# A change to a kernel

A Trainium2 kernel in Tile. Each change is traced through the code before it is run; then its result is given, and at the end why.

## The inputs

From the reference program:

~~~python
D_MODEL = 1024
BATCH = 1
SEQ = 512
DEPTH = 2
DEC_BATCH = 1
DEC_SEQ = 32
PAST_LEN = 256
CHUNK = 64
Q_BLOCK = 128
MIX_WIDTH = D_MODEL
FOX_HEADS = 8
FOX_HEAD_DIM = MIX_WIDTH // 2 // FOX_HEADS
FOX_WIDTH = FOX_HEADS * FOX_HEAD_DIM
MLA_HEADS = 4
MLA_NOPE_DIM = 128
MLA_ROPE_DIM = 64
MLA_V_DIM = MIX_WIDTH // 2 // MLA_HEADS
MLA_WIDTH = MLA_HEADS * MLA_V_DIM
MLA_Q_RANK = 256
MLA_KV_RANK = 128
ROPE_THETA = 10000.0
N_MEM = 256
X_HEADS = 4
X_HEAD_DIM = D_MODEL // X_HEADS
D_FF = 4 * D_MODEL
EPS = 1e-6
FORGET_BIAS = 2.0
IN_SPLITS = [FOX_WIDTH, 2 * FOX_WIDTH, 3 * FOX_WIDTH, 3 * FOX_WIDTH + FOX_HEADS,
             3 * FOX_WIDTH + FOX_HEADS + MLA_Q_RANK,
             3 * FOX_WIDTH + FOX_HEADS + MLA_Q_RANK + MLA_KV_RANK]
IN_COLS = 3 * FOX_WIDTH + FOX_HEADS + MLA_Q_RANK + MLA_KV_RANK + MLA_ROPE_DIM
kernel_name = "hybrid_fox_mla_streaming_encoder_step"
~~~

The reference program's inputs, by name, type and shape:

~~~text
x_prompt: float32 [1, 512, 1024]
x_sample: float32 [1, 32, 1024]
mem_prompt: float32 [1, 256, 1024]
cache_fox_k: float32 [2, 1, 256, 8, 64]
cache_fox_v: float32 [2, 1, 256, 8, 64]
cache_fox_logf: float32 [2, 1, 256, 8]
cache_mla_ckv: float32 [2, 1, 256, 128]
cache_mla_krope: float32 [2, 1, 256, 64]
cache_mem_k: float32 [2, 1, 256, 4, 256]
cache_mem_v: float32 [2, 1, 256, 4, 256]
norm_mix: float32 [2, 1024]
w_in: float32 [2, 1024, 1992]
b_forget: float32 [2, 8]
mla_q_norm: float32 [2, 256]
w_uq: float32 [2, 256, 768]
mla_kv_norm: float32 [2, 128]
w_ukv: float32 [2, 128, 1024]
w_out: float32 [2, 1024, 1024]
norm_cross: float32 [2, 1024]
norm_mem: float32 [2, 1024]
w_xq: float32 [2, 1024, 1024]
w_mk: float32 [2, 1024, 1024]
w_mv: float32 [2, 1024, 1024]
w_xo: float32 [2, 1024, 1024]
norm_mlp: float32 [2, 1024]
w_up: float32 [2, 1024, 4096]
w_down: float32 [2, 4096, 1024]
norm_final: float32 [1024]
~~~

## The kernel

This version passes the check below. Parts that the changes do not touch are left out, as marked.

~~~python
from contextlib import ExitStack
import numpy as np
import concourse.bass as bass
import concourse.tile as tile
from concourse import mybir
F32 = mybir.dt.float32
F32R = mybir.dt.float32r
BF16 = mybir.dt.bfloat16
AF = mybir.ActivationFunctionType
ALU = mybir.AluOpType
AX = mybir.AxisListType
L = 2
D = 1024
NP = 512
NS = 32
NT = NP + NS
PAST = 256
HALF = NT // 2
NK = NT + PAST
EPS = 1e-6
NEG = -1e30
KT = D // 128
NMEM = 256
DFF = 4 * D
G_MIX, G_CROSS, G_MEM, G_MLP, G_FIN = 0, 16, 32, 48, 64
G_Q, G_KV, G_BF = 72, 76, 78
C_KA, C_KC, C_QA, C_QC, C_LO, C_SIGN = 0, 1, 9, 10, 18, 19
C_COLS = 20
GATE = slice(64, 96)
def halves(ap):
    return ap.rearrange("p (a b) -> p a b", a=2)
class Program:
    def __init__(self, ctx, tc, io):
        self.ctx, self.tc, self.nc, self.io = ctx, tc, tc.nc, io
        self.order = []
        self.raw = {}
        self.split = {}
        self.n_loaded = 0
        self.n_split = 0
    def setup(self):
        ctx, tc, nc, io = self.ctx, self.tc, self.nc, self.io
        PS = bass.MemoryType.PSUM
        one = ctx.enter_context(tc.tile_pool(name="one", bufs=1))
        self.wraw = ctx.enter_context(tc.tile_pool(name="wraw", bufs=2))
        self.wsp = ctx.enter_context(tc.tile_pool(name="wsp", bufs=3))
        self.tp = ctx.enter_context(tc.tile_pool(name="tp", bufs=5))
        self.rp = ctx.enter_context(tc.tile_pool(name="rp", bufs=2))
        self.pp = ctx.enter_context(tc.tile_pool(name="pp", bufs=4))
        self.sm = ctx.enter_context(tc.tile_pool(name="sm", bufs=12))
        self.ps_d = ctx.enter_context(tc.tile_pool(name="ps_d", bufs=2, space=PS))
        self.ps_s = ctx.enter_context(tc.tile_pool(name="ps_s", bufs=2, space=PS))
        self.ps_t = ctx.enter_context(tc.tile_pool(name="ps_t", bufs=2, space=PS))
        self.X = one.tile([128, KT, NT], F32, name="X")
        self.Ah = one.tile([128, KT, NT], F32R, name="Ah")
        self.Al = one.tile([128, KT, NT], F32R, name="Al")
        self.Bh = one.tile([128, KT, NT], F32R, name="Bh")
        self.Bl = one.tile([128, KT, NT], F32R, name="Bl")
        self.Rm = one.tile([128, NMEM], F32, name="Rm")
        self.ident = one.tile([128, 128], F32, name="ident")
        self.identb = one.tile([128, 128], BF16, name="identb")
        self.mask = one.tile([128, 288], BF16, name="mask")
        self.ones = one.tile([128, 128], F32, name="ones")
        self.g = one.tile([128, 80], F32, name="g")
        self.c = one.tile([128, C_COLS], F32, name="c")
        self.eps = one.tile([128, 2], F32, name="eps")
    def pool(self, name, side):
        ctx = ExitStack()
        p = ctx.enter_context(self.tc.tile_pool(name=name, bufs=1, side=side, reuse_waits="tile"))
        return ctx, p
    def open_mixers(self, l):
        self.fox_ctx, p = self.pool(f"fox{l}", "left")
        self.fox_pool = p
        self.K1, self.K2, self.Q1, self.Q2 = [[p.tile([128, NP], F32R, name=f"{n}{h}") for h in range(2)]
                                              for n in ("K1", "K2", "Q1", "Q2")]
        self.Ks = [p.tile([128, NK - NP], F32, name=f"Ks{h}") for h in range(2)]
        self.Qs = [p.tile([128, NS], F32, name=f"Qs{h}") for h in range(2)]
        self.CC = p.tile([128, NK], F32, name="CC")
        self.mla_ctx, p = self.pool(f"mla{l}", "right")
        self.mla_pool = p
        self.Kn = [p.tile([128, NK], F32, name=f"Kn{h}") for h in range(2)]
        self.qn = [p.tile([128, NT], F32, name=f"qn{h}") for h in range(2)]
        self.Qr1, self.Qr2 = [[p.tile([128, NP], F32R, name=f"{n}{h}") for h in range(2)] for n in ("Qr1", "Qr2")]
        self.qrs = p.tile([128, NS], F32, name="qrs")
        self.KR1 = p.tile([128, NP], F32R, name="KR1")
        self.KRs = p.tile([128, NK - NP], F32, name="KRs")
    def open_mem(self, l):
        self.mla_ctx.close()
        self.mem_ctx, p = self.pool(f"mem{l}", "right")
        self.KMh, self.KMl = [p.tile([128, 8, NMEM], F32R, name=n) for n in ("KMh", "KMl")]
        self.VMh, self.VMl = [p.tile([128, 2, D], F32R, name=n) for n in ("VMh", "VMl")]
    def open_cross(self, l):
        self.fox_ctx.close()
        self.cross_ctx, self.cross_pool = self.pool(f"cross{l}", "left")
    def close_cross(self):
        self.cross_ctx.close()
        self.mem_ctx.close()
    def load_x(self, k):
        self.nc.sync.dma_start(out=self.X[:, k], in_=self.io["xT"][k])
# ... lines 99 to 111 left out
    def late_loads(self):
        nc, io = self.nc, self.io
        for k in range(4, KT):
            self.load_x(k)
        nc.sync.dma_start(out=self.ident, in_=io["ident"])
        nc.sync.dma_start(out=self.c, in_=io["onehots"])
        self.mask_f = self.t_tile("maskf")
        nc.sync.dma_start(out=self.mask_f[:, :288], in_=io["masks"])
    def late_constants(self):
        nc = self.nc
        nc.gpsimd.tensor_copy(self.mask, self.mask_f[:, :288])
        nc.gpsimd.tensor_copy(self.identb, self.ident)
    def load_weights(self, upto):
        while self.n_loaded <= min(upto, len(self.order) - 1):
            i = self.n_loaded
            ap, pieces, _ = self.order[i]
            n = sum(pieces)
            t = self.wraw.tile([128, 1024], F32, tag="raw", name="raw")
            self.nc.sync.dma_start(out=t[:, :n], in_=ap)
            self.raw[i] = t
            self.n_loaded += 1
    def split_piece(self, i, j):
# ... lines 134 to 140 left out
        if spare:
            h, lo = self.K1[j], self.K2[j]
        else:
            h = self.wsp.tile([128, 512], F32R, tag="wh", name="wh")
            lo = self.wsp.tile([128, 512], F32R, tag="wl", name="wl")
        r = self.raw[i][:, off:off + n]
        nc.scalar.copy(h[:, :n], r)
        nc.vector.tensor_tensor(lo[:, :n], r, h[:, :n].bitcast(F32), ALU.subtract)
        out[j] = (h, lo)
        if None not in out:
            self.raw.pop(i)
            self.n_split += 1
            self.load_weights(self.n_split + 1)
    def split_weights(self, upto, part=None):
        upto = min(upto, len(self.order) - 1)
        while self.n_split <= upto:
            i = self.n_split
            for j in range(len(self.order[i][1])):
                if part is not None and i == upto and j >= part:
                    return
                self.split_piece(i, j)
    def add_weights(self, ap, pieces, spare=False):
        self.order.append((ap, pieces, spare))
        return len(self.order) - 1
    def mm3(self, outs, wh, wl, ah, al, cols, start, stop):
        nc = self.nc
        trio = ((wl, ah), (wh, ah), (wh, al))
        for n, (w, a) in enumerate(trio):
            for o, (c0, c1) in zip(outs, cols):
                nc.tensor.matmul(o, w, a[:, c0:c1], start=start and n == 0, stop=stop and n == 2)
    def dense(self, ap, m, ah, al, evac, ntok=NT, kt=KT, ahead=1, spare=False, turns=False):
        per = 512 // m if m == 128 else kt // 2
        idx = self.add_weights(ap, [per * m] * (kt // per), spare)
        cols = [(0, HALF), (HALF, NT)] if ntok == NT else [(0, ntok)]
        st = {}
        def step(k, part=range(2)):
            if k == 0 and part[0] == 0:
                if ahead:
                    self.split_weights(idx)
                st["w"] = self.split[idx]
                if spare:
                    st["ps"] = [self.ps_t.tile([128, 512], F32, tag="pt", name="pds") for _ in range(2)]
                else:
                    st["ps"] = self.ps_d.tile([128, 2, 512], F32, tag="d", name="pd")
            if ahead and k in (1, 4):
                self.split_weights(idx + 1, 1 if k == 1 else None)
            h, lo = st["w"][k // per]
            o = (k % per) * m
            outs = [(st["ps"][j][:m] if spare else st["ps"][:m, j])[:, :c1 - c0] for j, (c0, c1) in enumerate(cols)
                    if j in part]
            self.mm3(outs, h[:, o:o + m], lo[:, o:o + m], ah(k), al(k), [c for j, c in enumerate(cols) if j in part],
                     k == 0, k == kt - 1)
            if k == kt - 1 and part[-1] == 1:
                self.split.pop(idx)
        if turns:
            steps = []
            for j in range(2):
                steps += [(0.35, lambda k=k, j=j: step(k, [j])) for k in range(kt)]
                steps += [(0, lambda j=j: evac(j, st["ps"]))]
            return steps
        cost = 0.7 if ntok == NT else 0.33
        return [(cost, lambda k=k: step(k)) for k in range(kt)] + [(0, lambda: evac(st["ps"]))]
    def rsqrt(self, out, acc, scale, eps_col, eps, cols=((0, HALF), (HALF, NT))):
        nc = self.nc
        parts = []
        for c0, c1 in cols:
            ps = self.ps_s.tile([128, 512], F32, tag="s", name="pn")
            nc.tensor.matmul(ps[:, :c1 - c0], self.ones, acc[:, c0:c1], start=True, stop=True)
            parts.append((ps[:, :c1 - c0], slice(c0, c1)))
        n = cols[-1][1]
        l = self.t_tile("lt")
        for ps, c in parts:
            nc.scalar.activation(l[:, c], ps, AF.Ln, bias=self.eps[:, eps_col:eps_col + 1], scale=scale)
        nc.scalar.activation(out[:, :n], l[:, :n], AF.Exp, scale=-0.5)
        for ps, c in parts:
            nc.vector.scalar_tensor_tensor(l[:, c], ps, eps / scale, out[:, c], ALU.add, ALU.mult)
        nc.vector.scalar_tensor_tensor(l[:, :n], l[:, :n], -0.5 * scale, out[:, :n], ALU.mult, ALU.mult)
        nc.vector.scalar_tensor_tensor(out[:, :n], l[:, :n], 1.5, out[:, :n], ALU.add, ALU.mult)
    def split_x(self, k, goff):
        nc = self.nc
        g = self.g[:, goff + k:goff + k + 1]
        x = self.X[:, k]
        nc.scalar.activation(self.Ah[:, k], x, AF.Copy, scale=g)
        nc.vector.scalar_tensor_tensor(self.Al[:, k], x, g, self.Ah[:, k].bitcast(F32), ALU.mult, ALU.subtract)
    def prep(self, k, goff):
        self.split_x(k, goff)
        self.square(k)
    def square(self, k):
        nc = self.nc
        x = self.X[:, k]
        if k == 0:
            self.acc = self.rp.tile([128, NT], F32, tag="acc", name="acc", bufs=1)
            nc.scalar.activation(self.acc, x, AF.Square)
        else:
            sq = self.tp.tile([128, NT], F32, tag="t", name="sq")
            nc.scalar.activation(sq, x, AF.Square)
            nc.gpsimd.tensor_tensor(self.acc, self.acc, sq, ALU.add)
    def norm(self):
        self.R = self.rp.tile([128, NT], F32, tag="r", name="R")
        self.rsqrt(self.R, self.acc, 1.0 / D, 0, EPS)
    def softmax(self, ps, rows, n, P):
        nc = self.nc
        nm = self.sm.tile([128, 1], F32, tag="nm", name="nm")
        nc.vector.tensor_reduce(nm[:rows], ps[:rows, :n], AX.X, ALU.max, negate=True)
        ss = self.sm.tile([128, 1], F32, tag="ss", name="ss")
        nc.scalar.activation(P[:rows, :n], ps[:rows, :n], AF.Exp, bias=nm[:rows], accum_out=ss[:rows])
        return P, rows, n, ss
    def scale(self, P, rows, n, ss):
        nc = self.nc
        ri = self.sm.tile([128, 1], F32, tag="ri", name="ri")
        nc.vector.reciprocal(ri[:rows], ss[:rows])
        nc.vector.tensor_scalar(P[:rows, :n], P[:rows, :n], ri[:rows], None, ALU.mult)
        return P
    def p_tile(self):
        return self.pp.tile([128, 512], F32, tag="p", name="P")
    def put_mixed(self, kt, cols, ps, rows=slice(0, 128)):
        nc = self.nc
        nc.scalar.copy(self.Bh[rows, kt, cols], ps)
        nc.vector.tensor_tensor(self.Bl[rows, kt, cols], ps, self.Bh[rows, kt, cols].bitcast(F32), ALU.subtract)
    def transposed(self, P, i, PT):
        nc = self.nc
        pt = self.ps_t.tile([128, 4, 128], F32, tag="pt", name="pt")
        for j in range(i + 1):
            nc.tensor.transpose(pt[:, j], P[:, j * 128:(j + 1) * 128], self.ident)
        n = min(i + 1, 3)
        nc.scalar.copy(PT[:, 0:n, i * 128:(i + 1) * 128], pt[:, 0:n])
        if i == 3:
            nc.vector.tensor_copy(PT[:, 1, 0:128], pt[:, 3])
    def pv_blocks(self, PT):
        for j in range(4):
            yield j, (PT[:, 1, 0:128] if j == 3 else PT[:, j, j * 128:512])
    def sample_transposed(self, P, rows):
        nc = self.nc
        pt = self.ps_t.tile([128, 4, 128], F32, tag="pt", name="pts")
        PTs = self.pp.tile([128, 192], F32, tag="pts", name="PTs", bufs=1)
# ... lines 276 to 282 left out
    def fox(self, l, pair, F):
        nc = self.nc
        st = {}
        units = []
        for hh in range(2):
            for i in range(4):
                def first(hh=hh, i=i):
                    n = (i + 1) * 128
                    ps = self.ps_s.tile([128, 512], F32, tag="s", name="S")
                    w = max(n, 256)
                    for m, (q, k, r) in enumerate(((self.Q1, self.K1, 96), (self.Q2, self.K2, 128))):
                        nc.tensor.matmul(ps[:, :w], q[hh][:r, i * 128:n], k[hh][:r, :w], start=m == 0, stop=False)
                    nc.tensor.matmul(ps[:, i * 128:n], self.identb, self.mask[:, 0:128], start=False, stop=True)
                    st[hh, i] = self.softmax(ps, 128, n, self.p_tile())
                def mid(hh=hh, i=i):
                    st[hh, i] = self.scale(*st[hh, i])
                def second(hh=hh, i=i):
                    if i == 0:
                        st["PT", hh] = self.fox_pool.tile([128, 3, 512], F32, tag="PT", name="PT", bufs=2)
                    self.transposed(st.pop((hh, i)), i, st["PT", hh])
                units.append([first, mid, second, []])
        def last():
            pv = self.ps_t.tile([128, 512], F32, tag="pt", name="pv")
            blocks = [list(self.pv_blocks(st["PT", hh])) for hh in range(2)]
            for j in range(4):
                for hh in range(2):
                    nc.tensor.matmul(pv[64 * hh:64 * hh + 64, j * 128:512], F["v"][:, j, 64 * hh:64 * hh + 64],
                                     blocks[hh][j][1], start=j == 0, stop=j == 3)
            self.put_mixed(pair, slice(0, 512), pv)
        units[-1][3] = [last]
        def sfirst():
            ps = self.ps_s.tile([128, 512], F32, tag="s", name="Ss")
            for hh in range(2):
                nc.tensor.matmul(ps[32 * hh:32 * hh + 32, :288], self.Qs[hh][:96], self.Ks[hh][:96],
                                 start=True, stop=False, skip_group_check=True)
            nc.tensor.matmul(ps[:64, :32], self.identb[:64, :64], self.mask[:64, 256:288],
                             start=False, stop=True, skip_group_check=True)
            st["s"] = self.softmax(ps, 64, 288, self.p_tile())
        def smid():
            st["s"] = self.scale(*st["s"])
        def ssecond():
            st["sT"] = self.sample_transposed(st.pop("s"), 64)
        def slast():
            o = self.ps_t.tile([128, 4, 128], F32, tag="pt", name="os")[:, 0, :32]
            for b in range(3):
                r = 32 if b == 0 else 128
                for hh in range(2):
                    nc.tensor.matmul(o[64 * hh:64 * hh + 64], F["v"][:r, 4 + b, 64 * hh:64 * hh + 64],
                                     st["sT"][:r, b, 32 * hh:32 * hh + 32], start=b == 0, stop=b == 2)
            self.put_mixed(pair, slice(NP, NT), o)
        units.append([sfirst, smid, ssecond, [slast]])
        return units
    def mla(self, l, pair, F):
        nc = self.nc
        st = {}
        units = []
        for hh in range(2):
            for i in range(4):
                def first(hh=hh, i=i):
                    n = (i + 1) * 128
                    w = max(n, 256)
                    ps = self.ps_s.tile([128, 512], F32, tag="s", name="S")
                    for m, (q, r) in enumerate(((self.Qr1, 128), (self.Qr2, 64))):
                        nc.tensor.matmul(ps[:, :w], q[hh][:r, i * 128:n], self.KR1[:r, :w], start=m == 0, stop=False)
                    nc.tensor.matmul(ps[:, :n], self.qn[hh][:, i * 128:n], self.Kn[hh][:, :n], start=False, stop=False)
                    nc.tensor.matmul(ps[:, i * 128:n], self.identb, self.mask[:, 128:256], start=False, stop=True)
                    st[hh, i] = self.softmax(ps, 128, n, self.p_tile())
                def mid(hh=hh, i=i):
                    st[hh, i] = self.scale(*st[hh, i])
                def second(hh=hh, i=i):
                    if i == 0:
                        st["PT", hh] = self.fox_pool.tile([128, 3, 512], F32, tag="PT", name="PT", bufs=2)
                    self.transposed(st.pop((hh, i)), i, st["PT", hh])
                def last(hh=hh):
                    pv = self.ps_t.tile([128, 512], F32, tag="pt", name="pv")
                    for j, rhs in self.pv_blocks(st["PT", hh]):
                        nc.tensor.matmul(pv[:, j * 128:512], F["v"][hh][:, j], rhs, start=j == 0, stop=j == 3)
                    self.put_mixed(4 + 2 * pair + hh, slice(0, 512), pv)
                units.append([first, mid, second, [last] if i == 3 else []])
        def sfirst():
            ps = self.ps_s.tile([128, 512], F32, tag="s", name="Ss")
            for hh in range(2):
                r = slice(64 * hh, 64 * hh + 64)
                o = ps[32 * hh:32 * hh + 32, :288]
                nc.tensor.matmul(o, self.qn[hh][:, NP:NT], self.Kn[hh][:, NP:NK], start=True, stop=False)
                nc.tensor.matmul(o, self.qrs[r], self.KRs[r], start=False, stop=True)
            st["s"] = self.softmax(ps, 64, 288, self.p_tile())
        def smid():
            st["s"] = self.scale(*st["s"])
        def ssecond():
            st["sT"] = self.sample_transposed(st.pop("s"), 64)
        def slast():
            o = self.ps_t.tile([128, 4, 128], F32, tag="pt", name="os")
# ... lines 376 to 386 left out
    def cross(self, l, h, F):
        nc = self.nc
        st = {}
        units = []
        for i in range(4):
            def first(i=i):
                ps = self.ps_s.tile([128, 512], F32, tag="s", name="S")
                for k in range(2):
                    qh, ql = [x[:, i * 128:(i + 1) * 128] for x in F["q", h, k]]
                    kh, kl = self.KMh[:, 2 * h + k], self.KMl[:, 2 * h + k]
                    for m, (a, b) in enumerate(((ql, kh), (qh, kh), (qh, kl))):
                        nc.tensor.matmul(ps[:, :256], a, b, start=k == 0 and m == 0, stop=k == 1 and m == 2)
                st[i] = self.softmax(ps, 128, 256, self.p_tile())
            def mid(i=i):
                st[i] = self.scale(*st[i])
            def second(i=i):
                if i == 0:
                    st["PT"] = [self.cross_pool.tile([128, 2, 512], F32R, tag=n, name=n, bufs=2) for n in ("PTh", "PTl")]
                P = st.pop(i)
                pt = self.ps_t.tile([128, 4, 128], F32, tag="pt", name="pt")
# ... lines 407 to 412 left out
        def last(m):
            pv = self.ps_t.tile([128, 512], F32, tag="pt", name="pv")
            for j in range(2):
                c = slice(h * 256 + m * 128, h * 256 + (m + 1) * 128)
                vh, vl = self.VMh[:, j, c], self.VMl[:, j, c]
                ph, pl = [x[:, j] for x in st["PT"]]
                for n, (a, b) in enumerate(((vl, ph), (vh, ph), (vh, pl))):
                    nc.tensor.matmul(pv, a, b, start=j == 0 and n == 0, stop=j == 1 and n == 2)
            self.put_mixed(2 * h + m, slice(0, 512), pv)
        units[-1][3] = [lambda: last(0), lambda: last(1)]
        if h % 2 == 1:
            def sfirst():
                ps = self.ps_s.tile([128, 512], F32, tag="s", name="Ss")
                for hh in range(2):
                    for k in range(2):
                        nc.tensor.matmul(ps[32 * hh:32 * hh + 32, :256], F["qs", h - 1 + hh, k],
                                         F["ck", h - 1 + hh][:, k * 256:(k + 1) * 256], start=k == 0, stop=k == 1)
                st["s"] = self.softmax(ps, 64, 256, self.p_tile())
            def smid():
                st["s"] = self.scale(*st["s"])
            def ssecond():
                P = st.pop("s")
                pt = self.ps_t.tile([128, 4, 128], F32, tag="pt", name="pts")
                PTs = self.pp.tile([128, 192], F32, tag="pts", name="PTs", bufs=1)
                for j in range(2):
                    nc.tensor.transpose(pt[:, j, :64], P[:64, j * 128:(j + 1) * 128], self.ident[:64, :64])
                v = PTs[:, :128].rearrange("p (b r) -> p b r", b=2)
                nc.scalar.copy(v, pt[:, 0:2, :64])
                st["sT"] = v
            def slast():
                o = self.ps_t.tile([128, 4, 128], F32, tag="pt", name="os")
# ... lines 444 to 455 left out
        return units
    def scaled(self, out, ps, R, rows, scale=None):
        nc = self.nc
        if isinstance(ps, list):
            for j, p in enumerate(ps):
                c = slice(j * HALF, (j + 1) * HALF)
                nc.vector.tensor_tensor(out[:, c], p[rows, :HALF], R[rows, c], ALU.mult)
        elif scale is None:
            nc.vector.tensor_tensor(halves(out), ps[rows, :, :HALF], halves(R[rows]), ALU.mult)
        else:
            nc.vector.scalar_tensor_tensor(halves(out), ps[rows, :, :HALF], scale, halves(R[rows]), ALU.mult, ALU.mult)
    def rope(self, t, rows, out):
        nc = self.nc
        n = rows // 32
        sw = self.tp.tile([128, NT], F32, tag="t", name="sw")
        for b in range(n):
            s = b ^ 1
            nc.vector.tensor_copy(sw[32 * b:32 * b + 32], t[32 * s:32 * s + 32])
        cs = self.tp.tile([128, NT], F32, tag="t", name="cs")
        nc.sync.dma_start(out=cs[:rows], in_=self.io["cos"][:rows])
        nc.gpsimd.tensor_tensor(t[:rows], t[:rows], cs[:rows], ALU.mult)
        sn = self.tp.tile([128, NT], F32, tag="t", name="sn")
        nc.sync.dma_start(out=sn[:rows], in_=self.io["sin"][:rows])
        nc.gpsimd.tensor_tensor(sw[:rows], sw[:rows], sn[:rows], ALU.mult)
        nc.gpsimd.tensor_tensor(out, t[:rows], sw[:rows], ALU.add)
    def t_tile(self, name, n=NT, dt=F32):
        return self.tp.tile([128, n], dt, tag="t", name=name)
    def evac_tkf(self, st, ps):
        st["kr"] = self.t_tile("kr")
        self.scaled(st["kr"][:96], ps, self.R, slice(0, 96))
    def gate(self, l, st):
        nc, io = self.nc, self.io
        LF, f = self.Kn[0], GATE
        nc.sync.dma_start(out=LF[f, NT:NK], in_=io["c_logf"][l])
        a = st["fa"] = self.t_tile("fa")
        e = st["fe"] = self.t_tile("fe")
        nc.vector.tensor_scalar(a[f], st["kr"][f], self.g[f, G_BF + l:G_BF + l + 1], None, ALU.add)
        nc.vector.scalar_tensor_tensor(e[f], a[f], -1.0, a[f], ALU.mult, ALU.min)
        nc.scalar.activation(e[f], e[f], AF.Exp)
        nc.scalar.activation(e[f], e[f], AF.Ln, bias=1.0)
    def gate_sums(self, l, st):
        nc, io = self.nc, self.io
        LF, C, f = self.Kn[0], self.Kn[1], GATE
        nc.vector.scalar_tensor_tensor(LF[f, 0:NT], st.pop("fa")[f], 0.0, st.pop("fe")[f], ALU.min, ALU.subtract)
        nc.sync.dma_start(out=io["o_lf"][l], in_=LF[64:72, 0:NT])
        nc.vector.tensor_tensor_scan(C[f, 0:NP], LF[f, 0:NP], LF[f, 0:NP], 0.0, ALU.add, ALU.bypass)
        nc.vector.tensor_tensor_scan(C[f, NT:NK], LF[f, NT:NK], LF[f, NT:NK], 0.0, ALU.add, ALU.bypass)
        nc.vector.tensor_tensor_scan(C[f, NP:NT], LF[f, NP:NT], LF[f, NP:NT], C[f, NK - 1:NK], ALU.add, ALU.bypass)
        for c, h in ((slice(0, NP), self.K1[0]), (slice(NP, NK), self.K2[0])):
            h = h[f, :c.stop - c.start]
            nc.vector.tensor_copy(h, C[f, c])
            nc.vector.tensor_scalar(self.CC[f, c], h.bitcast(F32), self.c[f, C_SIGN:C_SIGN + 1], None, ALU.mult)
            nc.vector.scalar_tensor_tensor(self.CC[f, c], C[f, c], self.c[f, C_LO:C_LO + 1], self.CC[f, c],
                                           ALU.mult, ALU.add)
    def rotary_key(self, l, st):
        self.rope(st["kr"], 64, st["kr"][0:64])
        for r in range(2):
            self.nc.sync.dma_start(out=self.KRs[64 * r:64 * r + 64, NS:], in_=self.io["c_kr"][l])
    def split_kr(self, l, st):
        nc, kr = self.nc, st.pop("kr")
        nc.sync.dma_start(out=self.io["o_kr"][l], in_=kr[0:64])
        nc.sync.dma_start(out=self.KRs[0:64, 0:NS], in_=kr[0:64, NP:NT])
        nc.sync.dma_start(out=self.KRs[64:128, 0:NS], in_=kr[0:64, NP:NT])
        nc.scalar.copy(self.KR1[0:64], kr[0:64, 0:NP])
        nc.vector.tensor_tensor(self.KR1[64:128], kr[0:64, 0:NP], self.KR1[0:64].bitcast(F32), ALU.subtract)
    def gate_rows(self, out, cols, a, b):
        f = GATE
        self.nc.gpsimd.tensor_scalar(out[f], self.CC[f, cols], self.c[f, a:a + 1], self.c[f, b:b + 1], ALU.mult, ALU.add)
    def evac_fox_k(self, l, pair, ps):
        nc, io = self.nc, self.io
        t = self.t_tile("kt")
        self.scaled(t, ps, self.R, slice(0, 128))
        nc.sync.dma_start(out=io["o_fk"][l, 2 * pair:2 * pair + 2].rearrange("h d t -> (h d) t"), in_=t)
        for hh in range(2):
            h, r = 2 * pair + hh, slice(64 * hh, 64 * hh + 64)
            K1, K2, Ks = self.K1[hh], self.K2[hh], self.Ks[hh]
            nc.sync.dma_start(out=Ks[0:64, NS:], in_=io["c_fk"][l, h])
            nc.scalar.copy(K1[0:64], t[r, 0:NP])
            nc.vector.tensor_copy(K2[64:128], t[r, 0:NP])
            nc.vector.tensor_tensor(K2[0:64], t[r, 0:NP], (K2[64:128] if hh else K1[0:64]).bitcast(F32), ALU.subtract)
            nc.scalar.copy(Ks[0:64, 0:NS], t[r, NP:NT])
            self.gate_rows(K1, slice(0, NP), C_KA, C_KC + h)
            self.gate_rows(Ks, slice(NP, NK), C_KA, C_KC + h)
    def evac_fox_q(self, l, pair, ps):
        nc = self.nc
        for hh in range(2):
            h = 2 * pair + hh
            Q1, Q2, Qs = self.Q1[hh], self.Q2[hh], self.Qs[hh]
            t = self.t_tile("qt")
            self.scaled(t[0:64], ps, self.R, slice(64 * hh, 64 * hh + 64), 0.125)
            nc.scalar.copy(Q1[0:64], t[0:64, 0:NP])
            nc.vector.tensor_copy(Q2[0:64], t[0:64, 0:NP])
            nc.vector.tensor_tensor(Q2[64:128], t[0:64, 0:NP], Q1[0:64].bitcast(F32), ALU.subtract)
            nc.scalar.copy(Qs[0:64], t[0:64, NP:NT])
            self.gate_rows(Q1, slice(0, NP), C_QA, C_QC + h)
            self.gate_rows(Qs, slice(NP, NT), C_QA, C_QC + h)
    def evac_fox_v(self, l, pair, F, ps):
        nc, io = self.nc, self.io
        t = self.t_tile("vt")
        self.scaled(t, ps, self.R, slice(0, 128))
        nc.sync.dma_start(out=io["o_fv"][l, pair], in_=t)
        V = self.fox_pool.tile([128, 7, 128], F32, tag="v", name="V", bufs=2)
        nc.sync.dma_start(out=V[:, 5:7], in_=io["c_fv"][l, pair])
        F["v"], F["vt"] = V, t
    def turn_fox_v(self, F):
        nc = self.nc
        V, t = F["v"], F.pop("vt")
        pt = self.ps_t.tile([128, 4, 128], F32, tag="pt", name="ptv")
        for j in range(4):
            nc.tensor.transpose(pt[:, j], t[:, j * 128:(j + 1) * 128], self.ident)
        nc.scalar.copy(V[:, 0:4], pt)
        pt2 = self.ps_s.tile([128, 512], F32, tag="s", name="ptv2")
        nc.tensor.transpose(pt2[:32, :128], t[:, NP:NT], self.ident)
        nc.vector.tensor_copy(V[:32, 4], pt2[:32, :128])
# ... lines 570 to 585 left out
    def norm_cq(self, st):
        st["Rq"] = self.rp.tile([128, NT], F32, tag="r", name="Rq")
        self.rsqrt(st["Rq"], st["sq"], 0.75, 1, 192.0 * EPS)
    def evac_ckv(self, l, st, ps):
        nc, io = self.nc, self.io
        t = self.t_tile("ckv")
        self.scaled(t, ps, self.R, slice(0, 128))
        sq = self.t_tile("ckvs")
        nc.scalar.activation(sq, t, AF.Square)
        st["ckv"], st["ckvs"] = t, sq
    def norm_ckv(self, l, st):
        nc, io = self.nc, self.io
        t, sq = st["ckv"], st["ckvs"]
# ... lines 599 to 608 left out
    def uq_job(self, l, pair, F, st):
        idx = self.add_weights(self.io["w_uq"][l, pair], [384, 384])
        def step(m):
            self.split_weights(idx + m // 2, None if m == 0 else 1)
            ps = self.ps_d.tile([128, 2, 512], F32, tag="d", name="pd")
            cols = [(0, HALF), (HALF, NT)]
            outs = [ps[:, j, :HALF] for j in range(2)]
            for k in range(2):
                h, lo = self.split[idx][k]
                c = slice(m * 128, (m + 1) * 128)
                self.mm3(outs, h[:, c], lo[:, c], self.Bh[:, 6 + k], self.Bl[:, 6 + k], cols, k == 0, k == 1)
            if m:
                self.scaled(self.qn[m - 1], ps, st["Rq"], slice(0, 128))
            else:
                t = F["qr"] = self.t_tile("qr")
                self.scaled(t, ps, st["Rq"], slice(0, 128))
                self.rope(t, 128, t)
            if m == 2:
                self.split.pop(idx)
        return [(1.4, lambda m=m: step(m)) for m in range(3)]
    def split_qr(self, F):
        nc, t = self.nc, F.pop("qr")
        for hh in range(2):
            r = slice(64 * hh, 64 * hh + 64)
            Q1, Q2 = self.Qr1[hh], self.Qr2[hh]
            nc.scalar.copy(Q1[0:64], t[r, 0:NP])
            nc.vector.tensor_copy(Q1[64:128], t[r, 0:NP])
            nc.vector.tensor_tensor(Q2[0:64], t[r, 0:NP], Q1[r].bitcast(F32), ALU.subtract)
        nc.scalar.copy(self.qrs, t[:, NP:NT])
    def ukv_job(self, l, pair, F, st):
# ... lines 639 to 641 left out
        def kstep(hh):
            self.split_weights(idx + hh, 1)
            (h, lo), = self.split[idx]
            c = slice(hh * 128, (hh + 1) * 128)
            ps = self.ps_d.tile([128, 2, 512], F32, tag="d", name="pd")
            for j, n in enumerate((NP, NK - NP)):
                self.mm3([ps[:, j, :n]], h[:, c], lo[:, c], self.Bh[:, 2 + j], self.Bl[:, 2 + j], [(0, n)], True, True)
            nc.scalar.copy(self.Kn[hh][:, :NP], ps[:, 0, :NP])
            nc.vector.tensor_copy(self.Kn[hh][:, NP:], ps[:, 1, :NK - NP])
        def vstep(tt):
            (h, lo), = self.split[idx]
            if tt == 0:
                F["v"] = [self.mla_pool.tile([128, 7, 128], F32, tag="v", name="V", bufs=2) for _ in range(2)]
            ps = self.ps_d.tile([128, 2, 512], F32, tag="d", name="pd")
# ... lines 656 to 677 left out
    def mem_load(self, c):
        self.mt[c] = self.t_tile("mem", 512)
        self.nc.sync.dma_start(out=self.mt[c], in_=self.io["memT"][:, 2 * c:2 * c + 2].rearrange("p a t -> p (a t)"))
    def mem_prep(self, l, k):
        nc = self.nc
        m = self.mt[k // 2][:, k % 2 * NMEM:(k % 2 + 1) * NMEM]
        gc = G_MEM + 8 * l + k
        g = self.g[:, gc:gc + 1]
        nc.scalar.activation(self.Ah[:, k, :NMEM], m, AF.Copy, scale=g)
        nc.vector.scalar_tensor_tensor(self.Al[:, k, :NMEM], m, g, self.Ah[:, k, :NMEM].bitcast(F32),
                                       ALU.mult, ALU.subtract)
        if l == 0:
            if k == 0:
                nc.scalar.activation(self.Rm, m, AF.Square)
            else:
                nc.scalar.activation(m, m, AF.Square)
                nc.gpsimd.tensor_tensor(self.Rm, self.Rm, m, ALU.add)
    def mem_norm(self):
        self.rsqrt(self.Rm, self.Rm, 1.0 / D, 0, EPS, ((0, NMEM),))
    def evac_mk(self, l, m, ps):
        nc, io = self.nc, self.io
        t = self.t_tile("mk", NMEM)
        nc.vector.tensor_tensor(t, ps[:, 0, :NMEM], self.Rm, ALU.mult)
        nc.sync.dma_start(out=io["o_mk"][l, m], in_=t)
        nc.scalar.copy(self.KMh[:, m], t)
        nc.vector.tensor_tensor(self.KMl[:, m], t, self.KMh[:, m].bitcast(F32), ALU.subtract)
    def evac_mv(self, l, m, ps):
        nc, io = self.nc, self.io
        t = self.mvt = self.t_tile("mv", NMEM)
        nc.vector.tensor_tensor(t, ps[:, 0, :NMEM], self.Rm, ALU.mult)
        nc.sync.dma_start(out=io["o_mv"][l, m], in_=t)
    def turn_mv(self, m):
        nc, t = self.nc, self.mvt
        pt = self.ps_t.tile([128, 4, 128], F32, tag="pt", name="ptm")
        for j in range(2):
            nc.tensor.transpose(pt[:, j], t[:, j * 128:(j + 1) * 128], self.ident)
        vh, vl = [x[:, :, m * 128:(m + 1) * 128] for x in (self.VMh, self.VMl)]
        nc.scalar.copy(vh, pt[:, 0:2])
        nc.vector.tensor_tensor(vl, pt[:, 0:2], vh.bitcast(F32), ALU.subtract)
    def evac_xq(self, l, m, F, ps):
        nc, io, p = self.nc, self.io, self.cross_pool
        t = self.t_tile("xq")
        self.scaled(t, ps, self.R, slice(0, 128), 0.0625)
        h, k = divmod(m, 2)
        qh, ql = F["q", h, k] = [p.tile([128, NP], F32R, tag="q", name=n, bufs=6) for n in ("qh", "ql")]
        nc.scalar.copy(qh, t[:, :NP])
        nc.vector.tensor_tensor(ql, t[:, :NP], qh.bitcast(F32), ALU.subtract)
        F["qs", h, k] = p.tile([128, NS], F32, tag="qs", name="qs", bufs=5)
        nc.gpsimd.tensor_copy(F["qs", h, k], t[:, NP:NT])
        if k == 0:
            if h % 2 == 1:
                for g in (h - 1, h):
                    F["ck", g], F["cv", g] = [p.tile([128, 512], F32, tag=n, name=n, bufs=2) for n in ("ck", "cv")]
# ... lines 731 to 743 left out
    def finish(self, j, ps):
        nc = self.nc
        c, m = slice(j * HALF, (j + 1) * HALF), KT - 1
        x = self.X[:, m, c]
        nc.vector.tensor_tensor(x, ps[:, j, :HALF], x, ALU.add)
        self.sq[j] = self.t_tile("sqf", HALF)
        nc.scalar.activation(self.sq[j], x, AF.Square)
        nc.vector.tensor_tensor(self.sq[j], self.sq[j], self.acc[:, c], ALU.add)
        nc.scalar.mul(x, x, self.g[:, G_FIN + m:G_FIN + m + 1])
    def final_norm(self, j):
        nc = self.nc
        c = slice(j * HALF, (j + 1) * HALF)
        R = self.rp.tile([128, NT], F32, tag="r", name="R")
        self.rsqrt(R, self.sq[j], 1.0 / D, 0, EPS, ((0, HALF),))
        o = self.io["o_y"].rearrange("k p t -> p k t")
        for k0, n, eng in ((0, 2, 0), (2, 2, 1), (4, 2, 1), (6, 2, 1)) if j == 0 else (
                (6, 1, 1), (0, 2, 0), (2, 2, 0), (7, 1, 1), (4, 2, 0)):
# ... lines 761 to 764 left out
    def evac_up(self, j, ps):
        nc = self.nc
        t = self.t_tile("up")
        nc.vector.scalar_tensor_tensor(halves(t), ps[:, :, :HALF], 0.0, halves(self.R), ALU.max, ALU.mult)
        nc.scalar.activation(self.Bh[:, j], t, AF.Square)
        nc.gpsimd.tensor_tensor(t, t, t, ALU.mult)
        self.up[j] = t
    def rest_up(self, j):
        self.nc.vector.tensor_tensor(self.Bl[:, j], self.up.pop(j), self.Bh[:, j].bitcast(F32), ALU.subtract)
    def then(self, steps):
        for c, f in steps:
            self.D.append((c, f))
            self.now += c
    def stream(self, groups, end):
        units, t = [], []
        for us, t0, t1 in groups:
            d = (t1 - t0) / len(us)
            for n, u in enumerate(us):
                units.append(u)
                t.append((t0 + (n + 0.5) * d, d))
        for _ in range(3):
            t.append((t[-1][0] + t[-1][1], t[-1][1]))
        N = len(units)
        for n, (at, d) in enumerate(t):
            if n < N:
                self.events.append((at, units[n][0]))
            if 1 <= n < N + 1:
                self.events.append((at, units[n - 1][1]))
            if 2 <= n < N + 2:
                self.events.append((at + 0.35 * d, units[n - 2][2]))
            for k, f in enumerate(units[n - 3][3] if n >= 3 else []):
                self.events.append((at + (0.5 + 0.45 * k) * d, f))
        assert self.events[-1][0] <= end
    def opening(self, jobs):
        def do(f, *a):
            self.then([(0, lambda: f(*a))])
        def mm(*steps):
            for j, k in steps:
                self.then(jobs[j][k:k + 1])
# ... lines 804 to 837 left out
    def build(self):
        io = self.io
        A = (lambda k: self.Ah[:, k], lambda k: self.Al[:, k])
        B = (lambda k: self.Bh[:, k], lambda k: self.Bl[:, k])
        Am = (lambda k: self.Ah[:, k, :NMEM], lambda k: self.Al[:, k, :NMEM])
        self.D, self.events, self.now, self.up, self.sq, self.mt = [], [], 0.0, {}, {}, {}
        def bind(f, *a):
            return lambda ps: f(*a, ps)
        def at(steps, n, f, *a):
            return steps[:n] + [(0, lambda: f(*a))] + steps[n:]
        def behind(j0, j1, f, n0, n1):
            return j0[:n0] + [(0, f)] + j0[n0:-1], j1[:n1] + [j0[-1]] + j1[n1:]
        for l in range(L):
            st = {}
            fox = [{} for _ in range(4)]
            mla = [{} for _ in range(2)]
            def win(m, evac, cols=128, **kw):
                src = io["w_tkf"][l] if m is None else io["w_in"][l, m]
                return self.dense(src, cols, *A, evac, **kw)
            def foxjobs(p):
                jobs = [win(m + p, f) for m, f in ((0, bind(self.evac_fox_k, l, p)), (4, bind(self.evac_fox_q, l, p)),
                                                   (8, bind(self.evac_fox_v, l, p, fox[p])))[::-1 if p == 3 else 1]]
                return jobs
            self.then([(0, lambda l=l: self.open_mixers(l))])
            first = dict(ahead=0) if l == 0 else {}
            tkf = win(None, bind(self.evac_tkf, st), 96, **first)
            cq = [win(12 + j, bind(self.evac_cq, l, j, st), **first, spare=l == 0 and j == 1) for j in range(2)]
            ckv = win(14, bind(self.evac_ckv, l, st))
            f0 = foxjobs(0)
            if l == 0:
                self.opening([tkf] + cq)
                self.then([(0, self.late_constants)])
                tkf, cq = [], []
                ckv = at(ckv, 3, self.gate, l, st)
                f0[0] = at(f0[0], 2, self.gate_sums, l, st)
            else:
                tkf, cq[0] = behind(tkf, cq[0], self.norm, 7, 2)
                cq[1] = at(cq[1], 4, self.gate, l, st)
                ckv = at(ckv, 3, self.gate_sums, l, st)
            f0[0] = at(f0[0], 6, self.norm_cq, st)
            f0[1] = at(f0[1], 3, self.norm_ckv, l, st)
            f0[2] = at(f0[2], 4, self.rotary_key, l, st)
            for j in [tkf] + cq + [ckv] + f0:
                self.then(j)
            u0 = at(self.uq_job(l, 0, mla[0], st), 2, self.turn_fox_v, fox[0])
            u0 = at(u0, 1, self.split_kr, l, st)
            t0 = self.now
            self.then(u0)
            self.then(at(self.ukv_job(l, 0, mla[0], st), 5, self.split_qr, mla[0]))
            t1 = self.now + 2
            for j in foxjobs(1):
# ... lines 889 to 899 left out
            self.then(f3[0])
            self.then(at(f3[1], 3, self.turn_fox_v, fox[3]))
            for c in range(3):
                self.then([(0, lambda c=c: self.mem_load(c))])
            for k, (c, f) in enumerate(f3[2]):
                self.then([(c, f)])
                if k < KT:
                    self.then([(0, lambda l=l, k=k: self.mem_prep(l, k))])
                if k == 3:
                    self.then([(0, lambda: self.mem_load(3))])
            t5 = self.now
            self.then([(0, lambda l=l: self.open_mem(l))])
            mem = [self.dense(io["w_mk"][l, m], 128, *Am, bind(self.evac_mk, l, m), NMEM) for m in range(8)]
            mem += [self.dense(io["w_mv"][l, m], 128, *Am, bind(self.evac_mv, l, m), NMEM) for m in range(8)]
            for m in range(7):
                mem[9 + m] = at(mem[9 + m], 4, self.turn_mv, m)
            if l == 0:
                mem[0], mem[1] = behind(mem[0], mem[1], self.mem_norm, 7, 2)
# ... lines 918 to 927 left out
            X = {}
# ... lines 929 to 939 left out
            t.append(self.now)
            self.then(at(xo[0][6:], 3, self.split_weights, xo2) + xo[1][6:])
            self.then([(0, self.close_cross)])
            for j in xo[2:]:
                self.then(j)
            t[4] = t[3] + (t[4] - t[3]) * 5 / 8.6
            self.stream([(self.cross(l, h, X), t[h], t[h + 1]) for h in range(4)], t[3] + 8.4)
            goff = G_MIX + 8 if l == 0 else G_FIN
            for grp in range(4):
                up = [self.dense(io["w_up"][l, 8 * grp + j], 128, *A, bind(self.evac_up, j)) for j in range(8)]
                if grp == 0:
                    up[0], up[1] = behind(up[0], up[1], self.norm, 7, 2)
                fin = [l == L - 1 and grp == 3 and m == KT - 1 for m in range(8)]
                down = [self.dense(io["w_down"][l, grp, m], 128, *B, self.finish if fin[m] else
                                   bind(self.evac_x, m, goff if grp == 3 else None), turns=fin[m]) for m in range(8)]
# ... lines 955 to 974 left out
_OUTS = {
# ... lines 976 to 978 left out
def _blocks(w):
    l, kk, mm = w.shape
    return w.reshape(l, kk // 128, 128, mm // 128, 128).transpose(0, 3, 2, 1, 4).reshape(l, mm // 128, 128, kk)
def _layout(a):
# ... lines 983 to 1002 left out
    o["w_down"] = d.transpose(0, 1, 4, 3, 2, 5).reshape(L, 4, 8, 128, 1024)
    def cols(v):
        return v.reshape(-1, 128).T
    bf = np.zeros((128, L), f)
# ... lines 1007 to 1046 left out
def kernel(**inputs):
# ... lines 1048 to 1052 left out
    for name, a in arrays.items():
        io[name] = nc.dram_tensor(name, a.shape, mybir.dt.from_np(a.dtype), kind="ExternalInput").ap()
    for name, shape in _OUTS.items():
        io[name] = nc.dram_tensor(name, shape, F32, kind="ExternalOutput").ap()
# ... lines 1057 to 1061 left out
    def tokens(a, *shape):
        a = np.swapaxes(a, -1, -2)
        return [np.ascontiguousarray(a[..., s, :]).reshape(shape[0], 1, n, *shape[1:])
                for s, n in ((slice(0, NP), NP), (slice(NP, NT), NS))]
# ... lines 1066 to 1076 left out
~~~

## The check

Each version is built for the chip and then run in the instruction-level simulator with its race detector on. The run must end, and the outputs must be finite and agree with the reference within bounds. A version can fail by a data race, a semaphore race, a deadlock, NaN or inf, wrong values, a read of memory that it has not written, or a refusal by the build. The simulator fills memory that was never written with NaN and refuses most reads of bytes that still belong to an earlier tile. Tile gives a tile its slot at its first write; tiles of one tag take their slots in the order in which the code first writes them, while other ready work may be reordered; a deadlock over slots is found when the kernel is built. The race detector takes semaphore waits and drains, with what follows from them, as order. Queue order serves between TensorE's matmuls and transposes, except in the row-tile case below; on another engine it does not order a compute instruction's write after an earlier compute instruction's read, whatever the distance. It also counts as data races, when nothing orders them, two engines on one PSUM bank and 32-partition quadrant, reads included; two matmuls from different row tiles of one tiling mode into one bank and quadrant; and two Pool instructions in which different Q7 cores both read or both write the same 16 partitions, the cores being counted from each operand's start partition. A wait on an engine's compute instruction covers its earlier compute instructions. Most reads of SBUF or PSUM bytes last written under another tensor's name are refused, padding included.

## Change 1, to the kernel above

~~~diff
--- before.py
+++ after.py
@@ -145,7 +145,8 @@
             lo = self.wsp.tile([128, 512], F32R, tag="wl", name="wl")
         r = self.raw[i][:, off:off + n]
         nc.scalar.copy(h[:, :n], r)
-        nc.vector.tensor_tensor(lo[:, :n], r, h[:, :n].bitcast(F32), ALU.subtract)
+        eng = nc.gpsimd if j % 2 and i > 2 else nc.vector
+        eng.tensor_tensor(lo[:, :n], r, h[:, :n].bitcast(F32), ALU.subtract)
         out[j] = (h, lo)
         if None not in out:
             self.raw.pop(i)
@@ -470,7 +471,7 @@
         sw = self.tp.tile([128, NT], F32, tag="t", name="sw")
         for b in range(n):
             s = b ^ 1
-            nc.vector.tensor_copy(sw[32 * b:32 * b + 32], t[32 * s:32 * s + 32])
+            nc.scalar.copy(sw[32 * b:32 * b + 32], t[32 * s:32 * s + 32])
         cs = self.tp.tile([128, NT], F32, tag="t", name="cs")
         nc.sync.dma_start(out=cs[:rows], in_=self.io["cos"][:rows])
         nc.gpsimd.tensor_tensor(t[:rows], t[:rows], cs[:rows], ALU.mult)
@@ -503,7 +504,7 @@
         nc.vector.tensor_tensor_scan(C[f, NP:NT], LF[f, NP:NT], LF[f, NP:NT], C[f, NK - 1:NK], ALU.add, ALU.bypass)
         for c, h in ((slice(0, NP), self.K1[0]), (slice(NP, NK), self.K2[0])):
             h = h[f, :c.stop - c.start]
-            nc.vector.tensor_copy(h, C[f, c])
+            nc.scalar.copy(h, C[f, c])
             nc.vector.tensor_scalar(self.CC[f, c], h.bitcast(F32), self.c[f, C_SIGN:C_SIGN + 1], None, ALU.mult)
             nc.vector.scalar_tensor_tensor(self.CC[f, c], C[f, c], self.c[f, C_LO:C_LO + 1], self.CC[f, c],
                                            ALU.mult, ALU.add)
@@ -518,9 +519,15 @@
         nc.sync.dma_start(out=self.KRs[64:128, 0:NS], in_=kr[0:64, NP:NT])
         nc.scalar.copy(self.KR1[0:64], kr[0:64, 0:NP])
         nc.vector.tensor_tensor(self.KR1[64:128], kr[0:64, 0:NP], self.KR1[0:64].bitcast(F32), ALU.subtract)
-    def gate_rows(self, out, cols, a, b):
+    def gate_rows(self, pair, keys):
         f = GATE
-        self.nc.gpsimd.tensor_scalar(out[f], self.CC[f, cols], self.c[f, a:a + 1], self.c[f, b:b + 1], ALU.mult, ALU.add)
+        a, b = (C_KA, C_KC) if keys else (C_QA, C_QC)
+        for hh in range(2):
+            parts = ((self.K1, 0, NP), (self.Ks, NP, NK)) if keys else ((self.Q1, 0, NP), (self.Qs, NP, NT))
+            h = 2 * pair + hh
+            for out, c0, c1 in parts:
+                self.nc.gpsimd.tensor_scalar(out[hh][f], self.CC[f, c0:c1], self.c[f, a:a + 1],
+                                             self.c[f, b + h:b + h + 1], ALU.mult, ALU.add)
     def evac_fox_k(self, l, pair, ps):
         nc, io = self.nc, self.io
         t = self.t_tile("kt")
@@ -534,8 +541,6 @@
             nc.vector.tensor_copy(K2[64:128], t[r, 0:NP])
             nc.vector.tensor_tensor(K2[0:64], t[r, 0:NP], (K2[64:128] if hh else K1[0:64]).bitcast(F32), ALU.subtract)
             nc.scalar.copy(Ks[0:64, 0:NS], t[r, NP:NT])
-            self.gate_rows(K1, slice(0, NP), C_KA, C_KC + h)
-            self.gate_rows(Ks, slice(NP, NK), C_KA, C_KC + h)
     def evac_fox_q(self, l, pair, ps):
         nc = self.nc
         for hh in range(2):
@@ -544,11 +549,9 @@
             t = self.t_tile("qt")
             self.scaled(t[0:64], ps, self.R, slice(64 * hh, 64 * hh + 64), 0.125)
             nc.scalar.copy(Q1[0:64], t[0:64, 0:NP])
-            nc.vector.tensor_copy(Q2[0:64], t[0:64, 0:NP])
+            nc.scalar.copy(Q2[0:64], t[0:64, 0:NP])
             nc.vector.tensor_tensor(Q2[64:128], t[0:64, 0:NP], Q1[0:64].bitcast(F32), ALU.subtract)
             nc.scalar.copy(Qs[0:64], t[0:64, NP:NT])
-            self.gate_rows(Q1, slice(0, NP), C_QA, C_QC + h)
-            self.gate_rows(Qs, slice(NP, NT), C_QA, C_QC + h)
     def evac_fox_v(self, l, pair, F, ps):
         nc, io = self.nc, self.io
         t = self.t_tile("vt")
@@ -686,12 +689,14 @@
         nc.scalar.activation(self.Ah[:, k, :NMEM], m, AF.Copy, scale=g)
         nc.vector.scalar_tensor_tensor(self.Al[:, k, :NMEM], m, g, self.Ah[:, k, :NMEM].bitcast(F32),
                                        ALU.mult, ALU.subtract)
-        if l == 0:
-            if k == 0:
-                nc.scalar.activation(self.Rm, m, AF.Square)
-            else:
-                nc.scalar.activation(m, m, AF.Square)
-                nc.gpsimd.tensor_tensor(self.Rm, self.Rm, m, ALU.add)
+    def mem_square(self, k):
+        nc = self.nc
+        m = self.mt[k // 2][:, k % 2 * NMEM:(k % 2 + 1) * NMEM]
+        if k == 0:
+            nc.scalar.activation(self.Rm, m, AF.Square)
+        else:
+            nc.scalar.activation(m, m, AF.Square)
+            nc.gpsimd.tensor_tensor(self.Rm, self.Rm, m, ALU.add)
     def mem_norm(self):
         self.rsqrt(self.Rm, self.Rm, 1.0 / D, 0, EPS, ((0, NMEM),))
     def evac_mk(self, l, m, ps):
@@ -719,7 +724,7 @@
         t = self.t_tile("xq")
         self.scaled(t, ps, self.R, slice(0, 128), 0.0625)
         h, k = divmod(m, 2)
-        qh, ql = F["q", h, k] = [p.tile([128, NP], F32R, tag="q", name=n, bufs=6) for n in ("qh", "ql")]
+        qh, ql = F["q", h, k] = [p.tile([128, NP], F32R, tag="q", name=n, bufs=8) for n in ("qh", "ql")]
         nc.scalar.copy(qh, t[:, :NP])
         nc.vector.tensor_tensor(ql, t[:, :NP], qh.bitcast(F32), ALU.subtract)
         F["qs", h, k] = p.tile([128, NS], F32, tag="qs", name="qs", bufs=5)
@@ -855,9 +860,15 @@
                 src = io["w_tkf"][l] if m is None else io["w_in"][l, m]
                 return self.dense(src, cols, *A, evac, **kw)
             def foxjobs(p):
-                jobs = [win(m + p, f) for m, f in ((0, bind(self.evac_fox_k, l, p)), (4, bind(self.evac_fox_q, l, p)),
-                                                   (8, bind(self.evac_fox_v, l, p, fox[p])))[::-1 if p == 3 else 1]]
-                return jobs
+                def rows(j, keys):
+                    return j + [(0, lambda: self.gate_rows(p, keys))] if p else j
+                def k():
+                    return rows(win(p, bind(self.evac_fox_k, l, p)), True)
+                def q():
+                    return rows(win(4 + p, bind(self.evac_fox_q, l, p)), False)
+                def v():
+                    return win(8 + p, bind(self.evac_fox_v, l, p, fox[p]))
+                return [f() for f in ((k, q, v) if p < 3 else (v, q, k))]
             self.then([(0, lambda l=l: self.open_mixers(l))])
             first = dict(ahead=0) if l == 0 else {}
             tkf = win(None, bind(self.evac_tkf, st), 96, **first)
@@ -869,14 +880,15 @@
                 self.then([(0, self.late_constants)])
                 tkf, cq = [], []
                 ckv = at(ckv, 3, self.gate, l, st)
-                f0[0] = at(f0[0], 2, self.gate_sums, l, st)
             else:
                 tkf, cq[0] = behind(tkf, cq[0], self.norm, 7, 2)
                 cq[1] = at(cq[1], 4, self.gate, l, st)
-                ckv = at(ckv, 3, self.gate_sums, l, st)
-            f0[0] = at(f0[0], 6, self.norm_cq, st)
-            f0[1] = at(f0[1], 3, self.norm_ckv, l, st)
-            f0[2] = at(f0[2], 4, self.rotary_key, l, st)
+            f0[0] = at(f0[0], 5, self.norm_cq, st)
+            f0[1] = at(f0[1], 2, self.gate_sums, l, st)
+            f0[2] = at(f0[2], 6, self.rotary_key, l, st)
+            f0[2] = at(f0[2], 3, self.norm_ckv, l, st)
+            f0[2] = at(f0[2], 1, self.gate_rows, 0, True)
+            f0[2] = at(f0[2], 1, self.gate_rows, 0, False)
             for j in [tkf] + cq + [ckv] + f0:
                 self.then(j)
             u0 = at(self.uq_job(l, 0, mla[0], st), 2, self.turn_fox_v, fox[0])
@@ -905,10 +917,14 @@
                 self.then([(c, f)])
                 if k < KT:
                     self.then([(0, lambda l=l, k=k: self.mem_prep(l, k))])
+                    if l == 0 and k > 0:
+                        self.then([(0, lambda k=k: self.mem_square(k - 1))])
                 if k == 3:
                     self.then([(0, lambda: self.mem_load(3))])
             t5 = self.now
             self.then([(0, lambda l=l: self.open_mem(l))])
+            if l == 0:
+                self.then([(0, lambda: self.mem_square(7))])
             mem = [self.dense(io["w_mk"][l, m], 128, *Am, bind(self.evac_mk, l, m), NMEM) for m in range(8)]
             mem += [self.dense(io["w_mv"][l, m], 128, *Am, bind(self.evac_mv, l, m), NMEM) for m in range(8)]
             for m in range(7):
@@ -943,7 +959,8 @@
             for j in xo[2:]:
                 self.then(j)
             t[4] = t[3] + (t[4] - t[3]) * 5 / 8.6
-            self.stream([(self.cross(l, h, X), t[h], t[h + 1]) for h in range(4)], t[3] + 8.4)
+            self.stream([(self.cross(l, h, X), t[h] + (1.5 if h < 3 else 0.7), t[h + 1] + (1 if h < 2 else 0))
+                         for h in range(4)], t[3] + 8.4)
             goff = G_MIX + 8 if l == 0 else G_FIN
             for grp in range(4):
                 up = [self.dense(io["w_up"][l, 8 * grp + j], 128, *A, bind(self.evac_up, j)) for j in range(8)]
~~~

### Trace

1. The diff, hunk by hunk.
   - `split_piece`: the low half of odd pieces moves to `nc.gpsimd` for `i > 2` (tags "raw", "wh", "wl").
   - `rope`: the swap copies move to ScalarE (tag "t").
   - `gate_sums`: the copy of `C` into `K1[0]`/`K2[0]` rows 64:96 moves to ScalarE.
   - `gate_rows` now does both heads of a pair and leaves `evac_fox_k`/`evac_fox_q`. The `Q2[0:64]` copy moves to ScalarE.
   - `mem_prep` loses the squares to `mem_square` (`mt`, `Rm`).
   - Tag "q" in the cross pool goes from 6 to 8 slots.
   - `foxjobs` appends `gate_rows` for `p > 0`.
   - `gate_sums`, `norm_cq`, `norm_ckv`, `rotary_key` and pair 0's `gate_rows` get new places.
   - `mem_square(k - 1)` trails `mem_prep(k)`; the cross stream times shift.

2. Is the Pool subtraction legal? `r`, `h` and `lo` are SBUF tiles starting at partition 0, and Pool may touch SBUF. The first three weight jobs are tkf, cq0 and cq1, so the `spare` job is index 2 and stays on VectorE. For pieces of 512 columns, j=0 goes to VectorE and j=1 to Pool, both after the ScalarE copy of `h`. Tile tracks `lo` to the matmuls. The subtraction's operands all start at partition 0. This closes.

3. Are the ScalarE copies legal? In `rope`, `t[32*s:32*s+32]` goes to `sw[32*b:...]`, up to four 32-partition blocks at legal starts, all SBUF. Pool's in-place multiply of `t` comes after and touches the same bytes, so it is ordered by Tile. `Q2[0:64]` still gets the same values, rounded on the F32R write. Closed.

4. Does the "q" growth fit? The change adds 2 × 2048 = 4096 B.
   - Cross: 8×2048 + 5×128 + 2×2×4096 + 2×2×2048 = 16384 + 640 + 16384 + 8192 = 41600 B.
   - Fox: eight tiles of 2048 = 16384, `Ks` 2304, `Qs` 256, `CC` 3200, "PT" 2×6144 = 12288, "v" 2×3584 = 7168, together 41600 B.
   - Both are left-side pools that stand beside the mem pool: `open_mem` runs before `open_cross` closes fox. The printed cross tiles therefore need exactly what fox already needs beside mem. The space closes.

5. Can tag "t", with 5 slots, lock up? After the ckv job the known live tiles are `kr`, `fa`, `fe`, `ckv`, `ckvs`. `norm_cq` at index 5 of `f0[0]` wants `lt`, and `evac_fox_k` wants `kt`, while `gate_sums`, which frees `fa` and `fe`, is now later in code, at index 2 of `f0[1]`. Its first line, `nc.vector.scalar_tensor_tensor(LF[f, 0:NT], st.pop("fa")[f], ...)`, reads only `fa` and `fe` and writes `Kn[0]`. It depends on neither `lt` nor `kt`, so it is ready work that can go first. Two slots then serve `lt` and `kt`. `evac_cq` is left out; one more held tile is also met by the two released slots. Uq step 0 already asks for `kr`, `vt`, `qr`, `sw`, `cs`, `sn`, six tiles, with `split_kr` later. No cycle is shown.

6. Do the delayed squares read the right bytes? At k=1, `mem_prep(1)` precedes `mem_square(0)`, which writes `Rm`. At k=4, `mem_square(3)` uses `mt[1]`; the dictionary keys still hold the tiles. At the end, `mem_square(7)` runs before the mem jobs, and `mem_norm` comes in `mem[1]`. Each in-place square follows both reads of its half. `f3[2]` now has an extra entry, but `if k < KT` bounds the index at 7. Closed.

7. Do the stream times break the assert? With t[4]−t[3] near 5, head 3 has d = 4.3/5 = 0.86, and its last event is near 0.7 + 7.5×0.86 + 0.95×0.86 = 7.97, under 8.4. The job lists that fill `t` are left out; the last event moves earlier than before.

8. Is pair 0's `gate_rows` fed? `CC` is written in `gate_sums` within `f0[1]`; both calls are in `f0[2]`. They write rows 64:96 of `K1`, `Ks`, `Q1` and `Qs`, all before the fox stream. For p > 0 each call follows its own evacuation. `(v, q, k)` for p = 3 keeps weight order equal to run order. Closed.

9. Where does `gate_sums` now fall against `K2[0]`? It writes scratch: `(slice(NP, NK), self.K2[0])`, `h = h[f, :c.stop - c.start]`, then `nc.scalar.copy(h, C[f, c])`. That is `K2[0]` rows 64:96, columns 0:288.
   - Before, it ran at index 2 of `f0[0]` in layer 0, and in the ckv job in layer 1. Both precede `evac_fox_k` for pair 0, which ends `f0[0]` and rewrites the rows with `nc.vector.tensor_copy(K2[64:128], t[r, 0:NP])`.
   - Now `f0[0]` with its evacuation is complete first, and `gate_sums` comes at index 2 of `f0[1]`.
   - Tile keeps the program's write order, so `C[f, 512:800]` lands over the keys.

10. Does anything repair those rows before use? `gate_rows` rewrites `K1[f]`, `Ks[f]`, `Q1[f]` and `Qs[f]`, never `K2`. The next `K2[0]` write is the pair 1 evacuation, for a different head. The `K1[0]` scratch is repaired by `gate_rows(0, True)`; `K2[0]` is not.

11. Are the rows read? Fox's `first` uses `(self.Q2, self.K2, 128)`, all 128 rows. `Q2[64:128]` holds q minus its rounded part, and `K2[64:128]` should hold k. For head 0 of both layers, dimensions 0..31 and keys 0..287, the correction q_lo·k becomes q_lo·C. C is a running sum of log forget gates, plausibly tens in magnitude, and it jumps between columns 31 and 32 (chunk end to past start) and at 288. The values stay finite. The error is scaled by the small q_lo, so its size rests on F32R rounding, which the Trainium skill does not quantify. The kernel's three-product splits and rsqrt refinement suggest tight bounds, but the bounds are not printed.

12. Weighing: races, space and slots close on the printed lines. The overwritten `K2[0]` rows are certain on every schedule and corrupt head 0's scores in both layers. Only a loose tolerance would hide it. The forecast is finite but wrong values, with real doubt about the size.

Verdict before the run: it gives wrong values (chance of passing: 33 in 100).

### Result

The version deadlocked.

~~~text
DeadlockException: Deadlock detected!
Tile lt_522 (needed by I-523, InstActivation from kernel.py::214) is waiting for a slot of tag 't' of pool 'tp' (bufs=5); all of that tag's slots are held by ckv_472, ckvs_474, fa_430, fe_431, kr_363.
If the tiles on a line above must be live at the same time, raise bufs= for their tag or give some of them another tag.
  line 1074, in kernel: with tile.TileContext(nc) as tc, ExitStack() as ctx:
~~~

## Trying a fix

`lt_522` is the `lt` tile of `rsqrt`, first written by its `AF.Ln` activation and asked for by `norm_cq` at index 5 of `f0[0]`. Tag "t" has five slots, and five tiles are live there: `kr_363` until `split_kr`, `fa_430` and `fe_431` until `gate_sums`, `ckv_472` and `ckvs_474` likely until `norm_ckv`. The change put `gate_sums` at index 2 of `f0[1]`, after `norm_cq` and `kt`; step 5 relied on reordering, which did not rescue it. A repair must release two tiles before `lt`. Moving only `norm_cq` would still leave `kt` short. Putting `gate_sums` at index 2 of `f0[0]` serves both, and also places its `K2[0]` scratch before `evac_fox_k` writes keys there, closing the fault of steps 9 to 11.

~~~diff
--- before.py
+++ after.py
@@ -885,5 +885,5 @@
                 cq[1] = at(cq[1], 4, self.gate, l, st)
             f0[0] = at(f0[0], 5, self.norm_cq, st)
-            f0[1] = at(f0[1], 2, self.gate_sums, l, st)
+            f0[0] = at(f0[0], 2, self.gate_sums, l, st)
             f0[2] = at(f0[2], 6, self.rotary_key, l, st)
             f0[2] = at(f0[2], 3, self.norm_ckv, l, st)
~~~

With `fa` and `fe` gone, `kr`, `ckv`, `ckvs` and `lt` make four tiles; later two `qt` tiles make five, which fits. The keys overwrite the scratch in `K2[0]`, and pair 0's `gate_rows` repairs `K1[0]`. Layer 1 now holds `fa` and `fe` through `evac_ckv`, as layer 0 did. The left-out `norm_ckv` lines and the shifted cross stream, against "qs", "ck" and "cv" slots, remain the doubt; passing is likely. Chance of passing: 77 in 100.

The patched version passed the check.

The patched version passed, not run on a chip. The patch cures the shortage. "A repair must release two tiles before `lt`" is false: one free slot serves `lt`, and `kt` can follow in it, since `lt` ends inside `rsqrt`. The patch gives up the later place of `gate_sums`: layer 0 regains its old index, while layer 1 stays later than before.

## Why change 1 failed

The deciding rule is that a tile needs a free slot at its first write, and a release that is ordered behind that write cannot free one. The first part comes from the check's text, and `bufs=5` sets the limit. Before the change, `gate_sums` stood at index 2 of `f0[0]` in layer 0, or inside the ckv job in layer 1, ahead of `norm_cq` at index 6.

No printed line shows why the scheduler did not take `gate_sums`' first instruction early.

The build stops while the instructions are being ordered, so no program exists and nothing reaches a chip.

The trace in hindsight. Step 5 went wrong. It named the five holders and the moved release, then argued "so it is ready work that can go first". That took for granted that the scheduler would reach past the blocked `lt`. Each holder's last reader had to be listed against `norm_cq`, and none precedes it in code order. Its "No cycle is shown" gave no assurance, and step 12's claim that slots close was false. The uq example gave no support either: in `rope` the last reader of `cs` comes before the DMA that first writes `sn`, so at most five of those six tiles are live at once.

Steps 9 and 10 hold: in the failing version `gate_sums` writes `K2[0]` rows 64:96 after pair 0's keys. The build stopped before any values existed, and the patched version restores the order. Step 12's forecast of wrong values named another fault than the one that stopped the build. Step 6 is false in one clause: `behind` puts `mem_norm` at index 7 of `mem[0]`, and it is the evacuation of `mem[0]` that moves into `mem[1]`. Its conclusion stands, since `mem_square(7)` comes before all the mem jobs.

To carry over. When a change moves the last reader of long-held tiles later, list the tag's holders at each new request in code order. If they fill `bufs` and every release lies later in the code, do not count on reordering to free a slot unless a release is found that is not held behind the blocked write.
